# A change to a kernel

A Trainium2 kernel in Tile. Each change is traced through the code before it is run; then its result is given, and at the end why.

## The reference

~~~python
import numpy as np
def setup_inputs():
    batch, seq, dim = (32, 512, 2048)
    return {'x': np.random.randn(batch, seq, dim).astype(np.float32)}
def reference(x: np.ndarray) -> np.ndarray:
    half_dim = x.shape[-1] // 2
    x1, x2 = (x[..., :half_dim].copy(), x[..., half_dim:].copy())
    silu_x1 = x1 * (1 / (1 + np.exp(-x1)))
    return (silu_x1 * x2).astype(np.float32)
import numpy as _np_drawn
_drawn = setup_inputs
def setup_inputs():
    _np_drawn.random.seed(145520721)
    return _drawn()
~~~

## The kernel

This version passes the check below.

~~~python
from contextlib import ExitStack
import concourse.bass as bass
import concourse.tile as tile
from concourse import bass_utils, mybir
from concourse._compat import with_exitstack
@with_exitstack
def kernel_body(
    ctx: ExitStack,
    tc: tile.TileContext,
    x: bass.AP,
    out: bass.AP,
):
    nc = tc.nc
    P = nc.NUM_PARTITIONS
    x_flat = x.flatten_outer_dims()
    out_flat = out.flatten_outer_dims()
    num_rows, in_cols = x_flat.shape
    half = in_cols // 2
    dt = x_flat.dtype
    K = 8
    KC_EDGE = 2
    KS = 4
    OPENING = [
        (slice(0, None, 4), slice(0, 2)),
        (slice(2, None, 4), slice(0, 4)),
        (slice(2, None, 4), slice(4, None)),
        (slice(0, None, 4), slice(2, None)),
        (slice(1, None, 2), slice(None)),
    ]
    PLAN = [K] * (num_rows // (P * K))
    in_pool = ctx.enter_context(tc.tile_pool(name="in_pool", bufs=2))
    out_pool = ctx.enter_context(tc.tile_pool(name="out_pool", bufs=2))
    plan = []
    row = 0
    for k in PLAN:
        plan.append((row, k))
        row += P * k
    assert row == num_rows
    n_tiles = len(plan)
    def view(flat, i):
        row0, k = plan[i]
        return flat[row0:row0 + P * k].rearrange("(p k) d -> p k d", k=k)
    ctx.enter_context(tc.manual_schedule())
    loaded = {}
    def load(i):
        xt = in_pool.tile([P, K, in_cols], dt, name="xt")
        nc.sync.dma_start(out=xt[:, :plan[i][1], :], in_=view(x_flat, i))
        loaded[i] = xt
    def silu(ot, xt, c, ce):
        nc.scalar.activation(
            out=ot[:, c:ce, :],
            in_=xt[:, c:ce, :half],
            func=mybir.ActivationFunctionType.Silu,
        )
    def mul(ot, xt, c, ce):
        nc.vector.tensor_mul(
            out=ot[:, c:ce, :],
            in0=ot[:, c:ce, :],
            in1=xt[:, c:ce, half:],
        )
    load(0)
    load(1)
    for i in range(n_tiles):
        xt = loaded.pop(i)
        ov = view(out_flat, i)
        ot = out_pool.tile([P, K, half], dt, name="ot")
        if i < n_tiles - 1:
            kc = KC_EDGE if i == 0 else K
            for c in range(0, K, kc):
                silu(ot, xt, c, c + kc)
                mul(ot, xt, c, c + kc)
            for ps, ks in OPENING if i == 0 else [(slice(None), slice(None))]:
                nc.scalar.dma_start(out=ov[ps, ks], in_=ot[ps, ks])
            if i + 2 < n_tiles:
                load(i + 2)
            continue
        for c in range(0, K, KS):
            silu(ot, xt, c, c + KS)
            mul(ot, xt, c, c + KS)
        for c in range(0, K, KS):
            nc.scalar.dma_start(out=ov[:, c:c + KS], in_=ot[:, c:c + KS])
_INS = ['x']
_OUTS = [((32, 512, 1024), 'float32')]
def kernel(**inputs):
    import numpy as _np
    import concourse.bacc as _bacc
    import concourse.tile as _tile
    from concourse import mybir as _mybir
    from concourse.bass_utils import run_bass_kernel_spmd as _run
    nc = _bacc.Bacc("TRN2", target_bir_lowering=False, num_devices=1)
    arrays, args = {}, []
    for name in _INS:
        a = _np.ascontiguousarray(inputs[name])
        if a.dtype.kind in "iu":
            a = a.astype(_np.int64)
        arrays[f"in_{name}_dram"] = a
        args.append(nc.dram_tensor(f"in_{name}_dram", a.shape, _mybir.dt.from_np(a.dtype), kind="ExternalInput").ap())
    for i, (shape, dtype) in enumerate(_OUTS):
        dt = _mybir.dt.from_np(_np.dtype(dtype))
        args.append(nc.dram_tensor(f"out_{i}_dram", shape, dt, kind="ExternalOutput").ap())
    with _tile.TileContext(nc) as tc:
        kernel_body(tc, *args)
    r = _run(nc, [arrays], core_ids=[0])
    got = tuple(r.results[0][f"out_{i}_dram"] for i in range(len(_OUTS)))
    return got[0]
~~~

## The check

Each version is built for the chip and then run in the instruction-level simulator with its race detector on. The run must end, and the outputs must be finite and agree with the reference within bounds. A version can fail by a data race, a semaphore race, a deadlock, NaN or inf, wrong values, a read of memory that it has not written, or a refusal by the build. The simulator fills memory that was never written with NaN and refuses most reads of bytes that still belong to an earlier tile. Tile gives a tile its slot at its first write; tiles of one tag take their slots in the order in which the code first writes them, while other ready work may be reordered; a deadlock over slots is found when the kernel is built. The race detector takes semaphore waits and drains, with what follows from them, as order. Queue order serves between TensorE's matmuls and transposes, except in the row-tile case below; on another engine it does not order a compute instruction's write after an earlier compute instruction's read, whatever the distance. It also counts as data races, when nothing orders them, two engines on one PSUM bank and 32-partition quadrant, reads included; two matmuls from different row tiles of one tiling mode into one bank and quadrant; and two Pool instructions in which different Q7 cores both read or both write the same 16 partitions, the cores being counted from each operand's start partition. A wait on an engine's compute instruction covers its earlier compute instructions. Most reads of SBUF or PSUM bytes last written under another tensor's name are refused, padding included.

## Change 1, to the kernel above

~~~diff
--- before.py
+++ after.py
@@ -20,6 +20,7 @@
     K = 8
     KC_EDGE = 2
     KS = 4
+    WARM = 512
     OPENING = [
         (slice(0, None, 4), slice(0, 2)),
         (slice(2, None, 4), slice(0, 4)),
@@ -58,7 +59,10 @@
             in0=ot[:, c:ce, :],
             in1=xt[:, c:ce, half:],
         )
+    warm = ctx.enter_context(tc.tile_pool(name="warm_pool", bufs=1)).tile([P, 2, WARM], dt, name="warm")
     load(0)
+    nc.vector.memset(warm[:, 0, :], 0.0)
+    nc.scalar.dma_start(out=warm[:, 1, :], in_=warm[:, 0, :])
     load(1)
     for i in range(n_tiles):
         xt = loaded.pop(i)
~~~

### Trace

1. The diff, hunk by hunk.
   - Hunk 1 adds the constant `WARM = 512`.
   - Hunk 2 opens a new pool `warm_pool` (bufs=1) after `manual_schedule()` is entered, and makes a tile `warm` of shape [128, 2, 512] in fp32.
   - Between `load(0)` and `load(1)` it adds a VectorE memset of `warm[:, 0, :]` and a DMA on the ScalarE queue from `warm[:, 0, :]` to `warm[:, 1, :]`. No PSUM is touched.

2. Does the new tile fit? `xt` is 8 × 2048 × 4 = 65,536 bytes per partition, and two slots take 131,072. `ot` is 8 × 1024 × 4 = 32,768, and two slots take 65,536. `warm` takes 2 × 512 × 4 = 4,096. The sum is 200,704 bytes. The Trainium skill, on its SBUF page, leaves about 208 KiB after the descriptor scratch. The margin is about 12,100 bytes, so there is space.

3. Are the two instructions legal? `nc.vector.memset(warm[:, 0, :], 0.0)` is an fp32 write to SBUF by VectorE, 128 partitions by 512 contiguous elements. The DMA has both ends in SBUF, equal shapes [128, 512], equal dtype, no transpose and no accumulate. The skill's DMA page restricts casts and accumulates to GpSimd, and neither occurs here. Both patterns take partitions from dim 0, and the later step stays inside the row: offsets 0 to 511 for the source and 512 to 1023 for the destination. Each destination element is named once. Each partition moves one 2 KiB run, far below any descriptor limit.

4. Does the DMA read bytes that nobody has written? The source `warm[:, 0, :]` is written in full by the memset one line earlier, under the same tile. The half `warm[:, 1, :]` is only a destination; no later line reads `warm`. So no NaN fill is consumed and no other tensor's bytes are met.

5. Is the DMA ordered after the memset? They are on different queues: VectorE writes and the ScalarE queue issues. Tile records a read-after-write on the tile and makes the semaphore wait. `manual_schedule()` is entered before both; the same context covers `silu` on ScalarE feeding `mul` on VectorE and then `nc.scalar.dma_start`, which also need generated waits across the same engines. Hence the wait comes from the tile access history, not from the order chosen. The DMA's source and destination do not overlap, so it needs no order against itself.

6. Could the new wait make a cycle? Issue order on ScalarE becomes: warm DMA (waits for the memset), `silu` of tile 0 chunk 0 (waits for `load(0)`), and onward. VectorE starts with the memset, which waits for nothing, then `mul` chunk 0, which waits for `silu`. The sync queue has `load(0)`, `load(1)`, then `load(2)` after the readers of slot 0. Nothing that the memset needs is behind ScalarE, so the chain ends.

7. Are the slots of the old tags disturbed? `warm` has its own pool and one tile, first written once, so no later request awaits its release. `xt` still cycles in order: tiles 0 and 1 fill two slots, and tile 2 is loaded after tile 0's silu and mul. A middle trip, i=7, stores `ot` 7 and then loads tile 9 into the slot freed by tile 7. With 16,384 rows and 1,024 per tile there are 16 tiles; i=14 and 15 load nothing, and i=15 uses two chunks of 4. These indices are unchanged.

8. Does closing the pool cause trouble? `ctx` unwinds in reverse: `warm_pool` first, then the manual schedule, then `out_pool` and `in_pool`. The nesting is proper. The release of `warm` depends on the memset and the DMA, both issued near the start; no other tile takes those bytes.

9. Does the extra DMA upset completion counts? The DMA page warns that two DMAs in flight on one semaphore can satisfy a wait early. Here the counts and lanes are assigned by Tile for every DMA traced, the new one included; no printed line hard-codes a semaphore value that an additional transfer would shift.

10. Can values change? `OPENING` covers rows 0 mod 4, 2 mod 4 and odd, with k ranges 0:2 and 2:, 0:4 and 4:, and all, so every output element of tile 0 is stored once as before. `warm` feeds no output.

11. Forecast: the riskiest new access is the DMA's read of `warm[:, 0, :]` across engines, closed by the memset directly above on the same tile with Tile's generated wait. No fault was found; a pass is expected.

Verdict before the run: it passes the check (chance of passing: 94 in 100).

### Result

The version passed the check.

## Why change 1 passed

A near version read memory that it had not written, or went out of bounds:

~~~text
RuntimeError: Attempt to read data for sbuf tensor warm_66 (id: 6) accessed memory that's uninitialized
~~~

From that version to this one:

~~~diff
--- before.py
+++ after.py
@@ -61,6 +61,7 @@
         )
     warm = ctx.enter_context(tc.tile_pool(name="warm_pool", bufs=1)).tile([P, 2, WARM], dt, name="warm")
+    load(0)
+    nc.vector.memset(warm[:, 0, :], 0.0)
     nc.scalar.dma_start(out=warm[:, 1, :], in_=warm[:, 0, :])
-    load(0)
     load(1)
     for i in range(n_tiles):
~~~

The place most easily broken is the source of the added DMA. `nc.scalar.dma_start(out=warm[:, 1, :], in_=warm[:, 0, :])` reads half of a tile that no load fills, so those bytes must be written under the name `warm` before the read. The line that keeps this right is `nc.vector.memset(warm[:, 0, :], 0.0)`, which covers the whole source: 128 partitions by 512 fp32 elements. Both lines name the same tile, so Tile tracks the read-after-write between VectorE and the DMA and generates the wait.

The near version has the same DMA without the memset, and the simulator refuses it: "Attempt to read data for sbuf tensor warm_66 (id: 6) accessed memory that's uninitialized". `warm` is the only such tensor and this DMA is its only reader, so the message fixes the access. The diff between the two also moves `load(0)` ahead of the DMA; that line fills `xt`, not `warm`, and cannot supply the missing bytes. The deciding rule is the check's: a DMA's read of SBUF memory never written is refused.

Nothing else reads `warm`, the other half is only a destination, and the SBUF sum of 200,704 bytes stays below the about 208 KiB that the skill's SBUF page leaves.

On a chip. No chip run of this version is shown, and a pass in the simulator leaves that open.

The trace in hindsight. Step 4 decided it: the memset writes all of `warm[:, 0, :]` before the only read, and `warm[:, 1, :]` is never read. Step 5 closes the order through Tile's tracked dependency. The recount holds: 131,072 + 65,536 + 4,096 = 200,704 bytes, a margin of about 12,100; 16 tiles; i=7 loads tile 9. The pass settles the doubts of steps 5, 6 and 9 for the simulator. Steps 5 and 9 rest on Tile generating waits under `manual_schedule()`, which no printed line states.

To carry over. When a change adds a scratch tile and a DMA that reads it, check that an earlier instruction writes the full source slice under that same tile's name, even if the copied values are never used.
